# A change to a kernel

A Trainium2 kernel in raw Bass. Each change is traced through the code before it is run; then its result is given, and at the end why.

## The inputs

From the reference program:

~~~python
D_MODEL = 1024
BATCH = 1
SEQ = 512
DEPTH = 2
DEC_BATCH = 1
DEC_SEQ = 32
PAST_LEN = 1024
CHUNK = 64
KEY_BLOCK = 16
N_AB = (DEPTH + 1) // 2
N_C = DEPTH // 2
D_A = D_MODEL
P_A = 64
H_A = D_A // P_A
N_A = 128
G_A = 2
CONV_K = 4
CONV_DIM_A = D_A + 2 * G_A * N_A
H_B = 4
DK_B = D_MODEL // 2 // H_B
DV_B = D_MODEL // H_B
GLA_LOWRANK = 16
GLA_GATE_NORM = 16.0
HGRN_EXPAND = 128
H_C = D_MODEL // HGRN_EXPAND
DK_C = HGRN_EXPAND
DV_C = D_MODEL // H_C
D_C = H_C * DK_C
D_FF = 2816
EPS = 1e-6
TINY = 1e-30
IN_AB = D_A + CONV_DIM_A + H_A + 2 * H_B * DK_B + 2 * H_B * DV_B + GLA_LOWRANK
IN_C = 2 * D_C + 2 * H_C * DV_C
F32 = jnp.float32
kernel_name = 'hybrid_ssd_gla_hgrn2_macaron_stream'
~~~

The reference program's inputs, by name, type and shape:

~~~text
x_prompt: float32 [1, 512, 1024]
x_sample: float32 [1, 32, 1024]
state_ssm: float32 [1, 1, 16, 64, 128]
state_conv: float32 [1, 1, 3, 1536]
state_gla: float32 [1, 1, 4, 128, 256]
state_hgrn: float32 [1, 1, 8, 128, 128]
norm_ffn1: float32 [2, 1024]
ffn1_w_gu: float32 [2, 1024, 5632]
ffn1_w_down: float32 [2, 2816, 1024]
norm_mix: float32 [2, 1024]
ab_w_in: float32 [1, 1024, 5664]
ssm_conv_w: float32 [1, 4, 1536]
ssm_conv_b: float32 [1, 1536]
ssm_dt_bias: float32 [1, 16]
ssm_a_log: float32 [1, 16]
ssm_d: float32 [1, 16]
ssm_norm_w: float32 [1, 1024]
gla_w_gk: float32 [1, 16, 512]
gla_b_gk: float32 [1, 512]
gla_norm_w: float32 [1, 256]
ab_w_out: float32 [1, 2048, 1024]
c_w_in: float32 [1, 1024, 4096]
hgrn_lb_logits: float32 [1, 1024]
hgrn_norm_w: float32 [1, 128]
c_w_out: float32 [1, 1024, 1024]
norm_ffn2: float32 [2, 1024]
ffn2_w_gu: float32 [2, 1024, 5632]
ffn2_w_down: float32 [2, 2816, 1024]
norm_final: float32 [1024]
~~~

## The kernel

This version passes the check below. Parts that the changes do not touch are left out, as marked.

~~~python
from contextlib import ExitStack
import concourse.bass as bass
from concourse import mybir
F = mybir.dt.float32
FR = mybir.dt.float32r
I32 = mybir.dt.int32
ALU = mybir.AluOpType
ACT = mybir.ActivationFunctionType
ds = bass.ds
P = 128
D = 1024
KT = D // P
# ... lines 13 to 18 stand in the diff
FF = 2816
FT = FF // P
GROUPS = [(0, 12), (12, 10)]
# ... lines 22 to 35 left out
OPEN = 5
ORDER = [OPEN] + list(range(OPEN)) + list(range(OPEN + 1, KT))
# ... lines 38 to 43 left out
        for g, (_, nf) in enumerate(GROUPS):
# ... lines 45 to 64 left out
def build(nc, a, o):
    phases, unit_rows = dense_plan()
    plan = {name: (u, n, k) for name, u, n, k in phases}
    with ExitStack() as ctx:
        def sem(name):
            return ctx.enter_context(nc.semaphore(name))
        def at(name, shape, offset, dt=F):
            return nc.alloc_sbuf_tensor_at(name, [P] + list(shape), dt, offset=offset)
        def place(name, shape, where, dt=F):
            off, n = where[0], 4
            for s in shape:
                n *= s
            where[0] += (n + 63) // 64 * 64
            assert where[0] <= nc.sbuf_usable_end, (name, where[0], nc.sbuf_usable_end)
# ... lines 79 to 86 stand in the diff
        whi = [place(f"whi{s}", [12, P], w, FR) for s in range(2)]
        wlo_at = [w[0] + s * 12 * P * 4 for s in range(2)]
        wlo = [place(f"wlo{s}", [12, P], w, FR) for s in range(2)]
        RS = place("RS", [T], w)
        LR = place("LR", [T], w)
        HSS = at("HSS", [D], w[0])
        SQ = place("SQ", [T], w)
        ACC = place("ACC", [T], w)
        assert 2 * T >= D
# ... lines 96 to 103 left out
        free = w[0]
        w = [free]
        xin = place("xin", [NC + 1, D], w)
        rows = place("rows", [3, P], w)
        SSQ = place("SSQ", [NC + 1], w)
        RCOL = place("RCOL", [NC + 1], w)
        DG = place("DG", [NC + 1, P], w)
# ... lines 111 to 135 stand in the diff
        SZ = place("SZ", [2, T], w)
        XE = [place(f"XE{b}", [TP + 2 * (TS + 3)], w) for b in range(2)]
# ... lines 138 to 141 left out
        HIO = at("HIO", [KT, P], h0_at)
# ... lines 143 to 163 left out
        def scan_memory(tag, start, nv):
# ... lines 165 to 173 left out
            m["rh"], m["rm"] = LR, ACC
            m["si"] = at(tag + "si", [nv * P], raw_at[2] + 8 * P * 4)
# ... lines 176 to 181 left out
            return m
        GM = scan_memory("g_", keep_ab, 2)
# ... lines 184 to 200 stand in the diff
            return x[:, ds(m, 1), :].rearrange("p a t -> p (a t)")
        names = """hi_ready lo_ready unit_done pair_read consts_made vec_psum vec_ready x_psum h_ready
            xh_ready xl_ready sq_ready acc_done ms_ready rs_ready gate_scaled silu_done act_made ah_ready al_ready
# ... lines 204 to 206 left out
            y_weighted yh_ready yl_ready h0_psum h0_landed h0_ready hout_copied hout_stored scan_consts_made st_ready gk_psum pre_act forget_made clamped logs_made q_made g_taken far_placed att_ready last_done last_read b_ready e1_ready
            kd_exp kd_ready gk_read tree_diff tree_exp tree_made turned turned_read level_psum level_placed
            kv_psum s_ready o_psum o_copied o_mean o_rstd o_scaled oh_ready head_out s0_landed sp_stored ss_stored
            g_scaled gs_ready go_made goh_ready gol_ready squares_added gate_weights_clear gate_weights_landed step_exp yt_psum yt_copied x_cleared first_rows rows_late vec_late late_ready rs_col rs_diag rs_psum yf_ready y_col y_rs y_scaled ya_scaled""".split()
        S = {n: sem(n) for n in names}
# ... lines 212 to 223 left out
        def loop(e, lo, hi, body):
            if hi - lo >= 2:
                with engines[e].Fori(lo, hi) as i:
                    body(i)
            elif hi - lo == 1:
                body(lo)
        block = ctx.enter_context(nc.Block())
        @block.sync
        def _(sp):
# ... lines 233 to 298 left out
            def decay_rows(j):
                if j:
                    sp.wait_ge(S["y_psum"], j)
                sp.dma_start(LM[:, :, :, :].rearrange("p e c t -> p e (c t)"),
                             cum_rows[2 * j:2 * j + 2, 0:TP].unsqueeze(0).broadcast_to([P, 2, TP])).then_inc(S["lm_landed"], 16)
# ... lines 304 to 309 left out
            for b in range(2 * KT):
                col = (COL_XBC, COL_Z)[b % 2] + b // 2 * P
                load(u0 + b, (u0 + b) % 4, win[:, :, col:col + P], KT).then_inc(raw_landed[(u0 + b) % 4], 16)
                if b == 1:
# ... lines 314 to 317 left out
                    sp.dma_start(LMS[0:TS, :, :], cum_rows[:, TP:T].unsqueeze(0).broadcast_to([TS, HA, TS])).then_inc(S["lms_landed"], 16)
# ... lines 319 to 331 left out
            for n, (dst, src) in enumerate(((o["ssm_p"], HIO), (o["ssm_s"], HSIO))):
                sp.wait_ge(S["hout_copied"], n + 1)
                for e in range(2):
                    sp.dma_start(dst.rearrange(ssm, e=2)[e * PA:(e + 1) * PA], src[e * PA:(e + 1) * PA, :, :]).then_inc(S["hout_stored"], 16)
# ... lines 336 to 355 left out
            for k, c in enumerate((0, 1, 2, NC)):
                sp.wait_ge(S["y_scaled"], k + 1)
                dst = o["y_p"][0, c * CH:(c + 1) * CH, :] if c < NC else o["y_s"][0]
                sp.dma_start(dst, yout[0:CH if c < NC else TS, c, :]).then_inc(y_stored, 16)
# ... lines 360 to 363 left out
        def _(pool):
# ... lines 365 to 404 left out
            pool.wait_ge(S["unit_done"], plan["ab_heads"][0] + CREDIT)
# ... lines 406 to 410 left out
        def _(act):
# ... lines 412 to 414 left out
            def hi(ps, i, k):
# ... lines 416 to 419 left out
                A(whi[ps % 2][:, 0:k, :], raw[ps % 4][:, 0:k, :], ACT.Copy).then_inc(S["hi_ready"], 1)
            def run(name, evac, begun=False):
                u0, n, k = plan[name]
                steps = max(n // 4, 1)
                def body(i, skip=False):
                    for b in range(min(4, n)):
                        if b or not skip:
                            hi(u0 + b + 2, i, k)
                        evac(i, b)
                if begun:
                    body(0, True)
                loop("act", 1 if begun else 0, steps - 1, body)
                i = steps - 1
                for b in range(min(4, n)):
                    ahead = u0 + 4 * i + b + 2
                    if ahead < len(unit_rows):
                        hi(ahead, 0, unit_rows[ahead])
                    evac(i, b)
            def x_high(e, m, turn, final=False):
                hold("act", S["h_ready"], turn + (e * KT + 1))
                if not final:
                    A(tile(XH, m), tile(H, m), ACT.Copy, scale=vec[:, ds(m + NORM_COL[e], 1)]).then_inc(S["xh_ready"], 1)
            def x_square(e, m, turn):
                hold("act", S["acc_done"], turn + (9 * e - 8))
                A(SQ[:, :], tile(H, m), ACT.Square).then_inc(S["sq_ready"], 1)
# ... lines 445 to 447 left out
            def rms(e, name=None):
# ... lines 449 to 457 left out
                A(RS[:, :], LR[:, :], ACT.Exp, scale=-0.5).then_inc(S["rs_ready"], 1)
            hidden = [0]
            def ffn(tag, e, name=None, final=False):
                for g, (f0, nf) in enumerate(GROUPS):
                    base = hidden[0]
                    def up(i, b):
                        if b % 2 == 0:
                            hold("act", S["gate_scaled"], 2 * i + (base + b // 2 + 1))
                            A(TG[:, :], TG[:, :], ACT.Silu).then_inc(S["silu_done"], 1)
                        else:
                            hold("act", S["act_made"], 2 * i + (base + b // 2 + 1))
                            A(tile(AH, 2 * i + b // 2), AV[:, :], ACT.Copy).then_inc(S["ah_ready"], 1)
# ... lines 470 to 480 left out
            def last_outs(name, e):
# ... lines 482 to 498 left out
                A(yout[:, 3, :], yout[:, 3, :], ACT.Copy, scale=YRS[:, 3:4]).then_inc(S["ya_scaled"], 1)
# ... lines 500 to 507 left out
            def first_x(m):
                act.wait_ge(S["h_ready"], m + 1)
                A(XH[:, m, :], H[:, m, :], ACT.Copy, scale=vec[:, V_F1 + m:V_F1 + m + 1]).then_inc(S["xh_ready"], 1)
            def first_w(u):
                act.wait_ge(raw_landed[u], 16)
                A(whi[u][:, 0:KT, :], raw[u][:, 0:KT, :], ACT.Copy).then_inc(S["hi_ready"], 1)
# ... lines 514 to 538 left out
            A(RCOL[:, :], RCOL[:, :], ACT.Exp, scale=-0.5).then_inc(S["rs_col"], 1)
            hi(2, 0, KT)
            act.wait_ge(S["rs_psum"], 1)
            A(RS[:, :], PM[:, 0:2, :].rearrange("p s t -> p (s t)")[:, 0:T], ACT.Copy).then_inc(S["rs_ready"], 1)
# ... lines 543 to 552 left out
            ub, ux, uy = plan["ab_bc"][0], plan["ab_xz"][0], plan["ab_outy0"][0]
# ... lines 554 to 565 left out
            def first_tap(k):
                act.wait_ge(S["row_placed"], k + 1)
                act.drain()
                A(XLAST[:, 0:6 * NXT].rearrange("p (s r c) -> p c s r", s=2, r=3)[:, CONV[k], :, :],
                  XE[k % 2][:, TP:TP + 2 * (TS + 3)].rearrange("p (s r) -> p s r", s=2)[:, :, 0:3], ACT.Copy).then_inc(S["last_rows"], 1)
                A(CV[k % 2][:, :], XE[k % 2][:, 0:T + 3], ACT.Identity, scale=vec[:, V_CW + CONV[k]:V_CW + CONV[k] + 1],
                  bias=vec[:, V_CB + CONV[k]:V_CB + CONV[k] + 1]).then_inc(S["first_tap"], 1)
            def conv_silu(k):
                dst = BC[:, k, :] if k < 4 else XX[:, k % 2, :]
                act.wait_ge(S["conv_ready"], k + 1)
                A(dst[:, 0:TP], CV[k % 2][:, 0:TP], ACT.Silu)
                A(dst[:, TP:T], CV[k % 2][:, TP + 3:T + 3], ACT.Silu).then_inc(S["xc_ready"], 1)
# ... lines 578 to 604 left out
            def decays(j):
                A(LM[:, :, :, :], LM[:, :, :, :], ACT.Exp, scale=-1.0).then_inc(S["lm_exp"], 1)
# ... lines 607 to 627 left out
            def y_rstd(g):
# ... lines 629 to 631 left out
                A(RY[:, :], RY[:, :], ACT.Exp, scale=-0.5).then_inc(S["y_rstd"], 1)
            def y_high(m):
                act.wait_ge(S["y_weighted"], m + 1)
                A(YH[:, m, :], Y[:, m, :], ACT.Copy).then_inc(S["yh_ready"], 1)
# ... lines 636 to 714 left out
            def heads(name, nh, m, g0, scale, t0):
# ... lines 716 to 726 left out
                def store_states(j):
                    dst = lambda which: o[state_name + which][0, 0][j:j + 1, :, :].rearrange("h k v -> k (h v)")
                    act.dma_start(dst("_p"), m["s"][:, NC - 1, :]).then_inc(S["sp_stored"], 16)
                    act.dma_start(dst("_s"), m["s"][:, NC, :]).then_inc(S["ss_stored"], 16)
# ... lines 731 to 762 left out
                def decay(j):
                    act.wait_ge(S["b_ready"], j + g0 + 1)
                    A(e1[:, :], bw[:, :], ACT.Exp, scale=scale).then_inc(S["e1_ready"], 1)
                def end_decay(j):
                    for c in range(NC + 1):
                        t0, t1 = c * CH, (c + 1) * CH if c < NC else T
# ... lines 769 to 771 left out
                def exps(j, lo, up):
                    for n in range(lo, up):
                        act.wait_ge(S["tree_diff"], (LV - 2) * (j + g0) + (n + 1))
                        t = TP if n < 2 else T
                        A(m["xl"][:, n, 0:t], m["xl"][:, n, 0:t], ACT.Exp, scale=scale).then_inc(S["tree_exp"], 1)
# ... lines 777 to 781 left out
                def turned(j):
                    act.wait_ge(S["turned"], (nv + 1) * (j + 1) + t0)
                    for v in range(nv + 1):
                        if v < nv:
                            dst = m["vt"][:, :, v * P:(v + 1) * P]
                            A(dst[:, 0:NC, :], PM[:, 2 * v, :].rearrange("p (c k) -> p c k", c=NC), ACT.Copy)
                            A(dst[:, NC, :], PM[:, 2 * v + 1, 0:P], ACT.Copy)
                        else:
                            A(m["kt"][:, 0:3, :], PM[:, 1, P:4 * P].rearrange("p (c k) -> p c k", c=3), ACT.Copy)
                            rest = PM[:, 3, P:3 * P].rearrange("p (c k) -> p c k", c=2) if gla else PM[:, 2:4, HT:HT + P]
                            A(m["kt"][:, 3:NC + 1, :], rest, ACT.Copy)
                    act.drain().then_inc(S["turned_read"], 1)
                def far(j):
# ... lines 795 to 797 left out
                    for e in range(2):
                        at0 = 64 * e
# ... lines 800 to 818 left out
                def rstd(j):
                    act.wait_ge(S["o_mean"], j + g0 + 1)
                    if not gla and j + 1 < nh:
                        act.wait_ge(S["turned"], (nv + 1) * (j + 2) + t0)
                    A(two(m["rh"][:, :]), PM[:, 0:2, 0:HT] if gla else PM[:, 2:4, 0:HT], ACT.Ln, scale=1.0 / (nv * P), bias=eps[:, 0:1])
                    act.drain()
                    A(m["rh"][:, :], m["rh"][:, :], ACT.Exp, scale=-0.5).then_inc(S["o_rstd"], 1)
                def out_hi(j):
                    if not gla:
                        act.wait_ge(S["o_scaled"], j + 1)
                        A(COH[:, j, :], m["o"][:, 0, :], ACT.Copy).then_inc(S["oh_ready"], 1)
# ... lines 830 to 900 left out
            def gated_hi(m):
                act.wait_ge(S["go_made"], m + 1)
                A(GOH[:, m, :], ON[:, m, :], ACT.Copy).then_inc(S["goh_ready"], 1)
# ... lines 904 to 934 left out
            def last_hgrn():
# ... lines 936 to 954 left out
                def square(turn):
                    act.wait_ge(S["acc_done"], max(turn - 1, 0) + (9 * 5 - 8))
                    A((SQ, CM["e1"])[turn % 2][:, :], H[:, ORDER[turn], :], ACT.Square).then_inc(S["sq_ready"], 1)
# ... lines 958 to 988 left out
        def _(dve):
            TT, STT, TSC = dve.tensor_tensor, dve.scalar_tensor_tensor, dve.tensor_scalar
            def lo(u):
                k = unit_rows[u]
                dve.wait_ge(S["hi_ready"], u + 1)
                TT(wlo[u % 2][:, 0:k, :], raw[u % 4][:, 0:k, :],
                   whi[u % 2][:, 0:k, :].bitcast(F), ALU.subtract).then_inc(S["lo_ready"], 1)
            def lo_ahead(u0, b, i, k, last):
# ... lines 997 to 1003 left out
                TT(wlo[u % 2][:, 0:k, :], raw[u % 4][:, 0:k, :],
                   whi[u % 2][:, 0:k, :].bitcast(F), ALU.subtract).then_inc(S["lo_ready"], 1)
            def run(name, evac):
                u0, n, k = plan[name]
                def body(i, last=False):
                    for b in range(4):
                        hold("dve", S["unit_done"], 4 * i + (u0 + b + 1 + CREDIT))
                        evac(4 * i + b, u0 + b, b)
                        lo_ahead(u0, b, i, k, last)
                loop("dve", 0, n // 4 - 1, body)
                body(n // 4 - 1, True)
# ... lines 1015 to 1021 left out
            def x_low(e, m, turn):
                hold("dve", S["xh_ready"], turn + (e * KT + 1))
                STT(tile(XL, m), tile(H, m), vec[:, ds(m + NORM_COL[e], 1)], tile(XH, m).bitcast(F),
                    ALU.mult, ALU.subtract).then_inc(S["xl_ready"], 1)
            def sum_square(e, turn):
                hold("dve", S["sq_ready"], turn + (e * KT - 7))
                TT(ACC[:, :], ACC[:, :], SQ[:, :], ALU.add)
                dve.drain().then_inc(S["acc_done"], 1)
            def x_out(e, m, final=False):
                if not final:
                    x_low(e, m, m)
                sum_square(e, m)
# ... lines 1034 to 1042 stand in the diff
                        if final:
                            if m >= 2:
                                dve.wait_ge(S["yt_psum"], m - 1)
                            TSC(YF[:, m % 2, :], H[:, m, :], vec[:, V_FIN + m:V_FIN + m + 1], None, ALU.mult).then_inc(S["yf_ready"], 1)
                        x_out(e, m, final)
                return evac
            hidden = [0]
            def ffn(tag, e, final=False, begun=False):
                if not begun:
                    lo(plan[f"{tag}_up0"][0] + 2)
                dve.wait_ge(S["rs_ready"], e)
                for g, (f0, nf) in enumerate(GROUPS):
# ... lines 1055 to 1065 stand in the diff
                            for b in range(2):
                                hold("dve", S["unit_done"], 4 * i + (u0 + 2 * t + b + 1 + CREDIT))
                                up(None, u0 + b, b)
# ... lines 1069 to 1071 left out
                            TT(AV[:, :], TG[:, :], TU[:, :], ALU.mult).then_inc(S["act_made"], 1)
                            dve.drain()
                            hold("dve", S["ah_ready"], 2 * i + (base + t + 1))
                            TT(tile(AL, 2 * i + t), AV[:, :], tile(AH, 2 * i + t).bitcast(F), ALU.subtract).then_inc(S["al_ready"], 1)
# ... lines 1076 to 1091 left out
            dve.sem_inc(S["pair_read"], CREDIT)
# ... lines 1093 to 1126 left out
            dve.memset(XE[0][:, 0:3], 0.0)
            dve.memset(XE[1][:, 0:3], 0.0)
# ... lines 1129 to 1132 left out
            def small(m, ps, b):
                TT(two(DTG[0:64, :]), pair(ps)[0:64], two(RS[0:64, :]), ALU.mult)
                dve.drain().then_inc(S["pair_read"], 1)
                dve.sem_inc(S["dt_in"], 1)
# ... lines 1137 to 1147 stand in the diff
                lo(ps + 2)
            def taps(k):
                e, cv = XE[k % 2], CV[k % 2]
                dve.wait_ge(S["first_tap"], k + 1)
                for n in range(1, 4):
                    col = V_CW + CONV[k] + NXT * n
                    last = STT(cv[:, :], e[:, n:n + T + 3], vec[:, col:col + 1], cv[:, :], ALU.mult, ALU.add)
# ... lines 1155 to 1157 left out
            def gate_row(m):
                ps = ux + 2 * m + 1
                dve.wait_ge(S["unit_done"], ps + 1 + CREDIT)
                TT(two(SZ[:, m % 2, :]), pair(ps), two(RS[:, :]), ALU.mult).then_inc(S["z_scaled"], 1)
                dve.drain().then_inc(S["pair_read"], 1)
# ... lines 1163 to 1170 left out
            def dt_plus():
                dve.wait_ge(S["dt_exp"], 1)
                TSC(U, E_, 1.0, None, ALU.add).then_inc(S["dt_plus"], 1)
# ... lines 1174 to 1279 left out
            def y_low(m):
                dve.wait_ge(S["yh_ready"], m + 1)
                TT(YL[:, m, :], Y[:, m, :], YH[:, m, :].bitcast(F), ALU.subtract).then_inc(S["yl_ready"], 1)
            def part(b):
                dve.wait_ge(S["unit_done"], uy + b + 1 + CREDIT)
# ... lines 1285 to 1363 left out
            def heads(name, nh, m, g0, weights, first, t0):
# ... lines 1365 to 1368 left out
                scale = 1.0 / 16.0
# ... lines 1370 to 1375 left out
                def units(h, b):
                    dve.wait_ge(S["unit_done"], 4 * h + (u0 + b + 1 + CREDIT))
                    if gla:
                        dst = (q_of(h), k_of(h), m["vw"][:, 0, 0:T], m["vw"][:, 1, 0:T])[b]
                        v = b - 2
                    else:
                        dst = (m["qr"][:, :], m["fr"][:, 0, :], m["vw"][:, 0, 0:T], m["gr"][:, :])[b]
                        v = 0 if b == 2 else -1
                    if v >= 0 and h:
                        dve.wait_ge(S["turned"], t0 + (nv + 1) * (h - 1) + v + 1)
# ... lines 1386 to 1389 left out
                    if gla and b == 0:
                        STT(two(dst), pair(u0 + b), float(P) ** -0.5, two(RS[:, :]), ALU.mult, ALU.mult).then_inc(S["st_ready"], 1)
                    else:
                        TT(two(dst), pair(u0 + b), two(RS[:, :]), ALU.mult).then_inc(S["st_ready"], 1)
                    dve.drain().then_inc(S["pair_read"], 1)
# ... lines 1395 to 1452 left out
                def add_squares(j):
                    if gla:
                        dve.wait_ge(S["o_copied"], j + 1)
                        TT(m["sq"][:, 0, :], m["sq"][:, 0, :], m["sq"][:, 1, :], ALU.add).then_inc(S["squares_added"], 1)
# ... lines 1457 to 1480 left out
                def out(j):
                    dve.wait_ge(S["o_rstd"], j + g0 + 1)
                    for v in range(nv):
                        dst = ON[:, 2 * j + v, :] if gla else m["o"][:, v, :]
# ... lines 1485 to 1510 left out
                dve.wait_ge(S["scan_consts_made"], first)
# ... lines 1512 to 1561 left out
            def gate(m):
                dve.wait_ge(S["unit_done"], plan["ab_g"][0] + m + 1 + CREDIT)
                TT(two(GG[:, m % 2, :]), pair(plan["ab_g"][0] + m), two(RS[:, :]), ALU.mult).then_inc(S["g_scaled"], 1)
                dve.drain().then_inc(S["pair_read"], 1)
# ... lines 1566 to 1569 left out
            def gated_lo(m):
                dve.wait_ge(S["goh_ready"], m + 1)
                TT(GOL[:, m, :], ON[:, m, :], GOH[:, m, :].bitcast(F), ALU.subtract).then_inc(S["gol_ready"], 1)
# ... lines 1573 to 1616 left out
            def last_hgrn():
                u0 = plan["c_open"][0]
                def part(m):
                    dve.wait_ge(S["unit_done"], u0 + m + 1 + CREDIT)
                    STT(two(H[:, m, :]), pair(u0 + m), 1.0, two(H[:, m, :]), ALU.mult, ALU.add)
                    dve.drain().then_inc(S["pair_read"], 1)
# ... lines 1623 to 1642 left out
                def whole(m, ps):
                    dve.wait_ge(S["unit_done"], ps + 1 + CREDIT)
                    residual(5, 1.0, False)(m, ps, 0)
                    dve.sem_inc(S["h_ready"], 1)
                def last_row(m):
                    if m < OPEN - 1:
                        dve.wait_ge(S["last_done"], m + 1)
                    else:
                        dve.wait_ge(S["unit_done"], plan["c_last"][0] + 1 + CREDIT)
                    STT(two(H[:, m, :]), PM[:, 2 * (m % 2):2 * (m % 2) + 2, 0:HT], 1.0, two(H[:, m, :]), ALU.mult, ALU.add)
                    dve.drain().then_inc(S["last_read" if m < OPEN - 1 else "pair_read"], 1)
# ... lines 1654 to 1699 left out
            TSC(LB[:, 3, :], LB[:, 2, :], -1.0, 1.0, ALU.mult, ALU.add)
# ... lines 1701 to 1703 left out
            ffn("l1f2", 6, final=True)
            dve.wait_ge(S["y_rs"], 1)
            for c in (0, 1, 2, NC):
                n = CH if c < NC else TS
                TSC(yout[0:n, c, :], yout[0:n, c, :], YRS[0:n, c:c + 1], None, ALU.mult).then_inc(S["y_scaled"], 1)
# ... lines 1709 to 1748 stand in the diff
                def before(p, r):
                    if p < 2:
                        pe.wait_ge((hs, ls)[p], (hbase, lbase)[p] + r + 1)
                return before
            def mean_square(e):
                pe.wait_ge(S["acc_done"], 9 * e)
                for s in range(2):
                    last = mm(PM[:, s, 0:HT], ones[:, :], ACC[:, s * HT:(s + 1) * HT], start=True, stop=True)
                last.then_inc(S["ms_ready"], 1)
            def x_parts(e):
                return parts_of(S["xh_ready"], S["xl_ready"], e * KT, e * KT)
            hidden = [0]
            def turn_out(m):
# ... lines 1762 to 1766 left out
                    pe.transpose(PM[:, b, c * P:(c + 1) * P], YF[:, m % 2, c * CH:(c + 1) * CH], ident[:, :])
                pe.transpose(PM[0:TS, b + 1, 0:P], YF[:, m % 2, TP:T], ident[:, :]).then_inc(S["yt_psum"], 1)
# ... lines 1769 to 1786 stand in the diff
            for n in range(WARM):
                pe.transpose(PD[:, 0, 0:P], ident[:, :], ident[:, :])
            pe.wait_ge(S["first_rows"], 16)
            mm(PD[:, 2, 0:16], rows[0:16, 0, :], ident[0:16, 0:16], start=True, stop=True).then_inc(S["vec_psum"], 1)
            pe.wait_ge(S["x_cleared"], 1)
            def turn_x(m):
# ... lines 1793 to 1801 left out
                mm(PM[:, b + 1, 0:TS], xin[:, NC, m * P:(m + 1) * P], ident[:, 0:TS], start=True, stop=True).then_inc(S["x_psum"], 1)
            def high_rows(u, r):
                if r == 0:
# ... lines 1805 to 1819 stand in the diff
                pe.wait_ge(S["h_ready"], KT)
                pe.wait_ge(S["rs_diag"], 1)
                for c in range(NC):
                    mm(PM[:, 0, c * P:(c + 1) * P], ones[:, :], DG[:, c, :], start=True, stop=True)
                mm(PM[:, 1, 0:TS], ones[0:TS, :], DG[0:TS, NC, 0:TS], start=True, stop=True).then_inc(S["rs_psum"], 1)
# ... lines 1825 to 1846 left out
                high_rows(1, r)
            low_rows(0, 6, KT)
# ... lines 1849 to 1871 stand in the diff
                for m in range(KT):
                    last = pe.transpose(PM[:, m // 4, (m % 4) * P:(m % 4 + 1) * P], H0[:, m, :], ident[:, :])
                last.then_inc(S["h0_psum"], 1)
            def dt_turn():
                pe.wait_ge(S["dt_in"], 1)
                for c in range(NC + 1):
                    t1 = min((c + 1) * CH, T)
                    last = mm(PM[0:t1 - c * CH, 2, c * HA:(c + 1) * HA], DTG[0:HA, c * CH:t1], ident[0:HA, 0:HA], start=True, stop=True)
                last.then_inc(S["dt_turned"], 1)
            def dt_sums():
# ... lines 1882 to 1885 left out
                mm(PM[:, 3, n + NC * HA:2 * n], ones[0:TS, :], dta[0:TS, NC, :], start=True, stop=True).then_inc(S["dct_psum"], 1)
# ... lines 1887 to 1915 left out
            def turn(j):
# ... lines 1917 to 1921 left out
                pe.transpose(PM[0:TS, 3, 0:P], XX[:, j % 2, TP:T], ident[:, :]).then_inc(S["x_turned"], 1)
            def products(j):
# ... lines 1924 to 1926 left out
                mm(PM[:, 3, 0:P], BT[:, NC, j // 4, :], XDE[:, NC, :], start=True, stop=True).then_inc(S["bx_psum"], 1)
            def mean(g):
                pe.wait_ge(S["y_summed"], 3 * g + 3)
                mm(PM[:, 0, :], ones[:, :], SQY[:, 0, 0:TP], start=True, stop=True)
                mm(PM[:, 1, 0:TS], ones[:, :], SQY[:, 0, TP:T], start=True, stop=True).then_inc(S["y_mean"], 1)
# ... lines 1932 to 1999 left out
            pe.transpose(PM[:, 1, P:2 * P], XLAST[:, :], ident[:, :])
            mean(1)
# ... lines 2002 to 2008 stand in the diff
                gla = nv == 2
                vt, kt, att, ac, s, si = (m[x] for x in ("vt", "kt", "att", "ac", "s", "si"))
                def logits(j):
                    if gla:
                        if j:
                            pe.wait_ge(S["gk_read"], j)
                        for e in range(2):
                            last = mm(PM[:, 2 + e, 512 - HT:512], WGK[0:64, j * P:(j + 1) * P], DTG[0:64, e * HT:(e + 1) * HT], start=True, stop=True)
                        last.then_inc(S["gk_psum"], 1)
                def turns(j):
# ... lines 2019 to 2022 left out
                    for v in range(nv):
# ... lines 2024 to 2026 left out
                        pe.transpose(PM[:, 2 * v + 1, 0:P], m["vw"][:, v, TP:TPAD], ident[:, :]).then_inc(S["turned"], 1)
# ... lines 2028 to 2030 left out
                    for c in range(3, NC + 1):
                        dst = PM[:, 3, (c - 2) * P:(c - 1) * P] if gla else PM[:, c - 1, HT:HT + P]
                        last = pe.transpose(dst, m["kd"][:, c * CH:(c + 1) * CH], ident[:, :])
                    last.then_inc(S["turned"], 1)
                def level(j, n):
# ... lines 2036 to 2045 left out
                    else:
                        l = m["xl"][:, n, :] if n < LV - 2 else m["kw"][:, j % 2, :]
                        r = m["xl"][:, n, :] if n < LV - 1 else m["qw"][:, j % 2, :]
                        bank, at0 = 2 + (n - 2) // 3, 160 * ((n - 2) % 3)
# ... lines 2050 to 2077 left out
                def squares(j):
# ... lines 2079 to 2081 left out
                    for e in range(2):
                        last = mm(PM[:, e if gla else 2 + e, 0:HT], ones[:, :], m["sq"][:, 0, e * HT:(e + 1) * HT], start=True, stop=True)
# ... lines 2084 to 2089 left out
                        level(j, n)
                def tree_end(j):
                    for n in range(5, LV):
# ... lines 2093 to 2105 stand in the diff
                    if gla:
                        part(h, 0, 0, KT)
                        if h >= 2:
# ... lines 2109 to 2131 left out
                    outputs(h - 1, h + 1)
                rows(nh, 4, 0, 5)
# ... lines 2134 to 2161 stand in the diff
                    pe.wait_ge(S["lo_ready"], ps + 1 + CREDIT)
                if q >= 2:
                    pe.wait_ge(S["last_read"], q - 1)
                for p, (wt, x) in enumerate(((whi, COH), (whi, COL), (wlo, COH))):
                    for e in range(2):
                        last = mm(PM[:, 2 * (q % 2) + e, 0:HT], wt[ps % 2][:, q, :], x[:, KT - 1, e * HT:(e + 1) * HT],
                                  start=(p == 0), stop=(p == 2))
                last.then_inc(S["last_done" if q < OPEN - 1 else "unit_done"], 1)
# ... lines 2170 to 2179 stand in the diff
            for c in range(NC + 1):
                n = CH if c < NC else TS
                last = mm(PD[0:n, 0, c:c + 1], ACC[:, c * CH:c * CH + n], ones[:, 0:1], start=True, stop=True)
# ... lines 2183 to 2205 left out
~~~

## The check

Each version is built for the chip and then run in the instruction-level simulator with its race detector on. The run must end, and the outputs must be finite and agree with the reference within bounds. A version can fail by a data race, a semaphore race, a deadlock, NaN or inf, wrong values, a read of memory that it has not written, or a refusal by the build. The simulator fills memory that was never written with NaN and refuses most reads of bytes that still belong to an earlier tile.

## Change 1, to the kernel above

~~~diff
--- before.py
+++ after.py
@@ -13,6 +13,10 @@
 TP, TS = 512, 32
 T = TP + TS
 HT = T // 2
+FRONT = 288
+REST = T - FRONT
+def JOINED(name):
+    return "up" in name or "down" in name
 CH = 128
 NC = TP // CH
 TPAD = TP + CH
@@ -79,8 +83,8 @@
             return at(name, shape, off, dt)
         w = [(nc.sbuf_base + 63) // 64 * 64]
         H = place("H", [KT, T], w)
-        XH = place("XH", [KT, T], w, FR)
-        XL = place("XL", [KT, T], w, FR)
+        XB = place("XB", [2, KT, T], w, FR)
+        XH, XL = XB[:, 0], XB[:, 1]
         raw_at = [w[0] + s * 12 * P * 4 for s in range(4)]
         raw = [place(f"raw{s}", [12, P], w) for s in range(4)]
         whi_at = [w[0] + s * 12 * P * 4 for s in range(2)]
@@ -111,25 +115,26 @@
         SQX = place("SQX", [D], w)
         WIDE = place("WIDE", [5, P], w)
         w = [free]
-        AH = place("AH", [12, T], w, FR)
-        AL = place("AL", [12, T], w, FR)
+        AB = place("AB", [2, 12, T], w, FR)
+        AH, AL = AB[:, 0], AB[:, 1]
         TG = place("TG", [T], w)
         TU = place("TU", [T], w)
         AV = place("AV", [T], w)
         YF = place("YF", [2, T], w)
         yout = place("yout", [NC + 1, D], w)
         YRS = place("YRS", [NC + 1], w)
+        RT = place("RT", [REST], w)
         w = [free]
         DTG = place("DTG", [T], w)
         WGK = place("WGK", [512], w)
         keep_ab = w[0]
         yh_at = w[0]
-        YH = place("YH", [KT, T], w, FR)
+        YB = place("YB", [2, KT, T], w, FR)
+        YH, YL = YB[:, 0], YB[:, 1]
         DTK = at("DTK", [7, NC + 1, HA], yh_at)
         ROWS = at("ROWS", [T], yh_at + T * 4)
         SQY = at("SQY", [2, T], yh_at + 4 * T * 4)
-        yl_at = w[0]
-        YL = place("YL", [KT, T], w, FR)
+        yl_at = yh_at + KT * T * 4
         Y = at("Y", [KT, T], yl_at)
         BC = place("BC", [4, T], w)
         XX = place("XX", [2, T], w)
@@ -184,17 +189,27 @@
         w = [GM["end"]]
         ON = place("ON", [KT, T], w)
         GG = place("GG", [2, T], w)
-        GOH = at("GOH", [KT, T], GM["xl_at"], FR)
-        GOL = at("GOL", [KT, T], GM["qw_at"], FR)
+        GOB = at("GOB", [2, KT, T], GM["xl_at"], FR)
+        GOH, GOL = GOB[:, 0], GOB[:, 1]
+        assert GM["qw_at"] == GM["xl_at"] + KT * T * 4
         CM = scan_memory("c_", free, 1)
         w = [CM["end"]]
-        COH = place("COH", [KT, T], w, FR)
-        COL = place("COL", [KT, T], w, FR)
+        COB = place("COB", [2, KT, T], w, FR)
+        COH, COL = COB[:, 0], COB[:, 1]
         PD = ctx.enter_context(nc.psum_tensor("PD", [P, 4, 512], F))
         PM = ctx.enter_context(nc.psum_tensor("PM", [P, 4, 512], F))
         cum_rows = nc.dram_tensor("cum_rows", (HA, T), F, kind="Internal").ap()
+        PDF = PD[:, :, :].rearrange("p b c -> p (b c)")
+        def line(b):
+            at0 = 1024 * (b % 2) + 512 - FRONT
+            return PDF[:, at0:at0 + T]
+        def rests(b):
+            at0 = 1024 * (b % 2) + 512
+            return PDF[:, at0:at0 + 2 * REST].rearrange("p (s t) -> p s t", s=2)
+        def joined(ps):
+            return any(u <= ps < u + n for name, (u, n, k) in plan.items() if JOINED(name))
         def pair(b):
-            return PD[:, 2 * (b % 2):2 * (b % 2) + 2, 0:HT]
+            return line(b).rearrange("p (s t) -> p s t", s=2)
         def two(x):
             return x.rearrange("p (s t) -> p s t", s=2)
         def tile(x, m):
@@ -1034,9 +1049,19 @@
             def clear_acc():
                 dve.memset(ACC[:, :], 0.0)
                 dve.drain().then_inc(S["acc_done"], 1)
+            def scaled_sum(dst, ps):
+                TT(dst, line(ps), RS[:, :], ALU.mult)
+                TT(RT[:, :], rests(ps)[:, 1, :], RS[:, FRONT:T], ALU.mult)
+                dve.drain().then_inc(S["pair_read"], 1)
+                TT(dst[:, FRONT:T], dst[:, FRONT:T], RT[:, :], ALU.add)
+                return dve.drain()
             def residual(e, scale, with_x, final=False):
                 def evac(m, ps, b):
                     STT(two(tile(H, m)), pair(ps), scale, two(tile(H, m)), ALU.mult, ALU.add)
+                    if joined(ps):
+                        dve.drain()
+                        h = tile(H, m)[:, FRONT:T]
+                        STT(h, rests(ps)[:, 1, :], scale, h, ALU.mult, ALU.add)
                     dve.drain().then_inc(S["pair_read"], 1)
                     if with_x:
                         dve.sem_inc(S["h_ready"], 1)
@@ -1055,11 +1080,9 @@
                     base = hidden[0]
                     def up(u, ps, b):
                         if b == 0:
-                            TT(two(TG[:, :]), pair(ps), two(RS[:, :]), ALU.mult).then_inc(S["gate_scaled"], 1)
-                            dve.drain().then_inc(S["pair_read"], 1)
+                            scaled_sum(TG[:, :], ps).then_inc(S["gate_scaled"], 1)
                             return
-                        TT(two(TU[:, :]), pair(ps), two(RS[:, :]), ALU.mult)
-                        dve.drain().then_inc(S["pair_read"], 1)
+                        scaled_sum(TU[:, :], ps)
                     u0, n, k = plan[f"{tag}_up{g}"]
                     def body(i, last=False, skip=False):
                         for t in range(2):
@@ -1137,11 +1160,10 @@
             run_low("ab_small", small, 1)
             ub, ux, uy = plan["ab_bc"][0], plan["ab_xz"][0], plan["ab_outy0"][0]
             def row(k, ps):
-                e, s0, s1 = XE[k % 2], PD[:, 2 * (ps % 2), :], PD[:, 2 * (ps % 2) + 1, :]
+                e, out = XE[k % 2], line(ps)
                 dve.wait_ge(S["unit_done"], ps + 1 + CREDIT)
-                TT(e[:, 3:3 + HT], s0[:, 0:HT], RS[:, 0:HT], ALU.mult)
-                TT(e[:, 3 + HT:3 + TP], s1[:, 0:TP - HT], RS[:, HT:TP], ALU.mult)
-                TT(e[:, TP + 6:T + 6], s1[:, TP - HT:HT], RS[:, TP:T], ALU.mult)
+                TT(e[:, 3:3 + TP], out[:, 0:TP], RS[:, 0:TP], ALU.mult)
+                TT(e[:, TP + 6:T + 6], out[:, TP:T], RS[:, TP:T], ALU.mult)
                 dve.tensor_copy(e[:, TP + 3:TP + 6], cst[:, :].rearrange("p (r c) -> p c r", r=3)[:, CONV[k], :])
                 dve.drain().then_inc(S["pair_read"], 1)
                 dve.sem_inc(S["row_placed"], 1)
@@ -1709,40 +1731,51 @@
         @block.tensor
         def _(pe):
             mm = pe.matmul
-            def unit(ps, i, k, rh, rl, before=None, order=None):
+            def row_products(ps, r, x, first, final, before=None):
+                out = line(ps)
+                front, rest = out[:, 0:FRONT], out[:, FRONT:T]
+                hi, lo = whi[ps % 2][:, r, :], wlo[ps % 2][:, r, :]
+                if before:
+                    before(0)
+                mm(front, hi, x[:, 0, r, 0:FRONT], start=first, stop=False)
+                if joined(ps):
+                    if before:
+                        before(1)
+                    mm(rests(ps), hi, x[:, :, r, FRONT:T], start=first, stop=False)
+                else:
+                    mm(rest, hi, x[:, 0, r, FRONT:T], start=first, stop=False)
+                    if before:
+                        before(1)
+                    mm(rest, hi, x[:, 1, r, FRONT:T], start=False, stop=False)
+                mm(front, hi, x[:, 1, r, 0:FRONT], start=False, stop=False)
+                mm(front, lo, x[:, 0, r, 0:FRONT], start=False, stop=final)
+                return mm(rest, lo, x[:, 0, r, FRONT:T], start=False, stop=final)
+            def unit(ps, i, k, x, before=None, order=None):
                 hold("pe", S["lo_ready"], 2 * i + (ps + 1 + CREDIT))
                 hold("pe", S["pair_read"], 2 * i + (ps - 1 + CREDIT))
                 for q, r in enumerate(order or range(k)):
-                    for p, (wt, x) in enumerate(((whi, rh), (whi, rl), (wlo, rh))):
-                        if before:
-                            before(p, q)
-                        for s in range(2):
-                            last = mm(PD[:, 2 * (ps % 2) + s, 0:HT], wt[ps % 2][:, r, :], x[:, r, s * HT:(s + 1) * HT],
-                                      start=(p == 0 and q == 0), stop=(p == 2 and q == k - 1))
+                    last = row_products(ps, r, x, q == 0, q == k - 1, before and (lambda p: before(p, q)))
                 last.then_inc(S["unit_done"], 1)
-            def run(name, rh, rl, before=None, after_first=None, order=None):
+            def run(name, x, before=None, after_first=None, order=None):
                 u0, n, k = plan[name]
-                unit(u0, 0, k, rh, rl, before, order)
+                unit(u0, 0, k, x, before, order)
                 if after_first:
-                    unit_rows(u0 + 1, 0, 3, k, rh, rl)
+                    unit_rows(u0 + 1, 0, 3, k, x)
                     after_first()
-                    unit_rows(u0 + 1, 3, k, k, rh, rl)
-                    run_rest(name, rh, rl)
+                    unit_rows(u0 + 1, 3, k, k, x)
+                    run_rest(name, x)
                 elif n > 1:
-                    unit(u0 + 1, 0, k, rh, rl)
-                    run_rest(name, rh, rl)
-            def run_rest(name, rh, rl):
+                    unit(u0 + 1, 0, k, x)
+                    run_rest(name, x)
+            def run_rest(name, x):
                 u0, n, k = plan[name]
-                loop("pe", 1, n // 2, lambda i: (unit(u0, i, k, rh, rl), unit(u0 + 1, i, k, rh, rl)))
-            def unit_rows(ps, r0, r1, k, rh, rl):
+                loop("pe", 1, n // 2, lambda i: (unit(u0, i, k, x), unit(u0 + 1, i, k, x)))
+            def unit_rows(ps, r0, r1, k, x):
                 if r0 == 0:
                     pe.wait_ge(S["lo_ready"], ps + 1 + CREDIT)
                     pe.wait_ge(S["pair_read"], ps - 1 + CREDIT)
                 for r in range(r0, r1):
-                    for p, (wt, x) in enumerate(((whi, rh), (whi, rl), (wlo, rh))):
-                        for s in range(2):
-                            last = mm(PD[:, 2 * (ps % 2) + s, 0:HT], wt[ps % 2][:, r, :], x[:, r, s * HT:(s + 1) * HT],
-                                      start=(p == 0 and r == 0), stop=(p == 2 and r == k - 1))
+                    last = row_products(ps, r, x, r == 0, r == k - 1)
                 if r1 == k:
                     last.then_inc(S["unit_done"], 1)
             def parts_of(hs, ls, hbase, lbase):
@@ -1769,18 +1802,18 @@
             def ffn(tag, e, start=0, final=False):
                 for g, (_, nf) in list(enumerate(GROUPS))[start:]:
                     if g == 0:
-                        run(f"{tag}_up{g}", XH, XL, x_parts(e), lambda: mean_square(e), ORDER if tag == "l1f2" else None)
+                        run(f"{tag}_up{g}", XB, x_parts(e), lambda: mean_square(e), ORDER if tag == "l1f2" else None)
                     else:
-                        run(f"{tag}_up{g}", XH, XL)
+                        run(f"{tag}_up{g}", XB)
                     before = parts_of(S["ah_ready"], S["al_ready"], hidden[0], hidden[0])
                     if g and final:
                         u0 = plan[f"{tag}_down{g}"][0]
                         for m in range(KT):
-                            unit(u0 + m, 0, nf, AH, AL, None if m else before)
+                            unit(u0 + m, 0, nf, AB, None if m else before)
                             if m:
                                 turn_out(m - 1)
                     else:
-                        run(f"{tag}_down{g}", AH, AL, before)
+                        run(f"{tag}_down{g}", AB, before)
                     hidden[0] += nf
             pe.sem_inc(S["unit_done"], CREDIT)
             pe.wait_ge(S["consts_made"], 2)
@@ -1805,15 +1838,15 @@
                     pe.wait_ge(S["hi_ready"], u + 1)
                 pe.wait_ge(S["xh_ready"], r + 1)
                 pe.wait_ge(S["xl_ready"], r + 1)
-                for p, x in enumerate((XH, XL)):
-                    for s in range(2):
-                        mm(PD[:, 2 * u + s, 0:HT], whi[u][:, r, :], x[:, r, s * HT:(s + 1) * HT], start=(p == 0 and r == 0), stop=False)
+                mm(line(u)[:, 0:FRONT], whi[u][:, r, :], XH[:, r, 0:FRONT], start=r == 0, stop=False)
+                mm(rests(u), whi[u][:, r, :], XB[:, :, r, FRONT:T], start=r == 0, stop=False)
+                mm(line(u)[:, 0:FRONT], whi[u][:, r, :], XL[:, r, 0:FRONT], start=False, stop=False)
             def low_rows(u, r0, r1):
                 if r0 == 0:
                     pe.wait_ge(S["lo_ready"], u + 1 + CREDIT)
                 for r in range(r0, r1):
-                    for s in range(2):
-                        last = mm(PD[:, 2 * u + s, 0:HT], wlo[u][:, r, :], XH[:, r, s * HT:(s + 1) * HT], start=False, stop=(r == KT - 1))
+                    for t0, t1 in ((0, FRONT), (FRONT, T)):
+                        last = mm(line(u)[:, t0:t1], wlo[u][:, r, :], XH[:, r, t0:t1], start=False, stop=(r == KT - 1))
                 if r1 == KT:
                     last.then_inc(S["unit_done"], 1)
             def rms_columns():
@@ -1849,23 +1882,23 @@
             rms_columns()
             low_rows(1, 0, KT)
             late_rows()
-            run_rest("l0f1_up0", XH, XL)
-            run("l0f1_down0", AH, AL, parts_of(S["ah_ready"], S["al_ready"], 0, 0))
+            run_rest("l0f1_up0", XB)
+            run("l0f1_down0", AB, parts_of(S["ah_ready"], S["al_ready"], 0, 0))
             hidden[0] += GROUPS[0][1]
             ffn("l0f1", 0, 1)
-            run("ab_small", XH, XL, x_parts(1))
+            run("ab_small", XB, x_parts(1))
             mean_square(1)
             ub, ux, uy = plan["ab_bc"][0], plan["ab_xz"][0], plan["ab_outy0"][0]
             def bc_rows(k, r0, r1):
-                unit_rows(ub + k, r0, r1, KT, XH, XL)
+                unit_rows(ub + k, r0, r1, KT, XB)
             def x_rows(m, r0, r1):
-                unit_rows(ux + 2 * m, r0, r1, KT, XH, XL)
+                unit_rows(ux + 2 * m, r0, r1, KT, XB)
             def z_rows(m, r0, r1):
-                unit_rows(ux + 2 * m + 1, r0, r1, KT, XH, XL)
+                unit_rows(ux + 2 * m + 1, r0, r1, KT, XB)
             def out_rows(b, r0, r1, first=False):
                 if first:
                     pe.wait_ge(S["yl_ready"], r1)
-                unit_rows(uy + b, r0, r1, 4, YH, YL)
+                unit_rows(uy + b, r0, r1, 4, YB)
             def first_states():
                 pe.wait_ge(S["rows_copied"], 1)
                 pe.wait_ge(S["h0_landed"], 32)
@@ -2002,7 +2035,7 @@
             out_rows(6, 0, 4)
             state_turn(1)
             out_rows(7, 0, 4)
-            run("ab_outy1", YH[:, 4:KT, :], YL[:, 4:KT, :], parts_of(S["yh_ready"], S["yl_ready"], 4, 4))
+            run("ab_outy1", YB[:, :, 4:KT, :], parts_of(S["yh_ready"], S["yl_ready"], 4, 4))
             def heads(name, nh, m, g0, t0, rows, before=None, after_first=None):
                 u0 = plan[name][0]
                 nv = m["nv"]
@@ -2093,13 +2126,13 @@
                         level(j, n)
                     products(j)
                 def own(h, b, r0, r1):
-                    unit_rows(u0 + 4 * h + b, r0, r1, KT, XH, XL)
-                unit(u0, 0, KT, XH, XL, before)
+                    unit_rows(u0 + 4 * h + b, r0, r1, KT, XB)
+                unit(u0, 0, KT, XB, before)
                 if after_first:
                     after_first()
                 logits(0)
                 for b in range(1, 4):
-                    unit(u0 + b, 0, KT, XH, XL)
+                    unit(u0 + b, 0, KT, XB)
                 logits(1)
                 for h in range(1, nh + 1):
                     part = own if h < nh else rows
@@ -2134,28 +2167,28 @@
                 squares(nh - 1)
                 rows(nh, 4, 5, KT)
             def gate_rows(h, b, r0, r1):
-                unit_rows(plan["ab_g"][0] + b, r0, r1, KT, XH, XL)
+                unit_rows(plan["ab_g"][0] + b, r0, r1, KT, XB)
             def open_rows(h, b, r0, r1):
                 r1 = min(r1, KT - 1)
                 if r0 < r1:
                     if r0 < KT - 2:
                         split = min(r1, KT - 2)
-                        unit_rows(plan["c_open"][0] + b, r0, split, KT - 1, COH, COL)
+                        unit_rows(plan["c_open"][0] + b, r0, split, KT - 1, COB)
                         r0 = split
                     if r0 < r1:
                         pe.wait_ge(S["head_out"], 4 + KT)
-                        unit_rows(plan["c_open"][0] + b, r0, r1, KT - 1, COH, COL)
+                        unit_rows(plan["c_open"][0] + b, r0, r1, KT - 1, COB)
             heads("ab_heads", 4, GM, 0, 0, gate_rows, None, lambda: (pe.wait_ge(S["hout_copied"], 2), pe.wait_ge(S["gate_weights_landed"], 16)))
             for b in range(5, KT):
                 gate_rows(4, b, 0, KT)
-            run("ab_outo", GOH, GOL, parts_of(S["goh_ready"], S["gol_ready"], 0, 0))
+            run("ab_outo", GOB, parts_of(S["goh_ready"], S["gol_ready"], 0, 0))
             ffn("l0f2", 2)
             ffn("l1f1", 3)
             heads("c_heads", 8, CM, 4, 12, open_rows, x_parts(4), lambda: mean_square(4))
             ps = plan["c_first"][0]
-            unit_rows(ps, 0, KT - 1, KT, COH, COL)
+            unit_rows(ps, 0, KT - 1, KT, COB)
             pe.wait_ge(S["head_out"], 4 + KT + 1)
-            unit_rows(ps, KT - 1, KT, KT, COH, COL)
+            unit_rows(ps, KT - 1, KT, KT, COB)
             def last_row(q):
                 ps = plan["c_last"][0]
                 if q == 0:
@@ -2170,10 +2203,10 @@
             for q in range(OPEN - 1):
                 last_row(q)
             ps = plan["c_rest"][0]
-            unit_rows(ps, 0, 2, KT, COH, COL)
+            unit_rows(ps, 0, 2, KT, COB)
             last_row(OPEN - 1)
-            unit_rows(ps, 2, KT, KT, COH, COL)
-            unit_rows(ps + 1, 0, KT, KT, COH, COL)
+            unit_rows(ps, 2, KT, KT, COB)
+            unit_rows(ps + 1, 0, KT, KT, COB)
             ffn("l1f2", 5, 0, True)
             turn_out(KT - 1)
             pe.wait_ge(S["acc_done"], 9 * 6)
~~~

### Trace

1. Hunks in order.
 - Constants FRONT=288, REST=256 and `JOINED`.
 - XH/XL, AH/AL, YH/YL, GOH/GOL and COH/COL become halves of XB, AB, YB, GOB and COB. RT (256 floats) is new. `yl_at` becomes arithmetic.
 - `line`, `rests`, `joined`; `pair` now views columns of PD that cross a bank edge.
 - DVE: `scaled_sum`, a second STT in `residual`, new `up` and new `row`.
 - PE: `row_products`, `unit`, `run`, `run_rest`, `unit_rows`, `high_rows`, `low_rows`, and their callers.

2. PSUM geometry. `at0 = 1024 * (b % 2) + 512 - FRONT` gives 224 for even b and 1248 for odd b.
 - Even `line`: columns 224..767. Front is 224..511 (bank 0), rest is 512..767 (bank 1). Odd: 1248..1535 (bank 2) and 1536..1791 (bank 3).
 - Even `rests`: columns 512..1023, exactly bank 1. Odd: 1536..2047, exactly bank 3.
 - Matmul widths are 288, 256 and 2*256=512. The Trainium skill's PSUM page limits a matmul to one bank and 512 fp32 columns. All three fit.

3. Can a start flag wipe a live sum? For a joined unit with r=0, `mm(front, hi, ..., start=first)` clears bank 0, and `mm(rests(ps), ..., start=first)` clears bank 1 and fills both halves. The later products have start False: xl into front, wlo into front, wlo into `rest`. These columns already have their bits set, so they add. The middle trip r=3 and last trip r=7 have no start. In a non-joined unit, front and rest each start once in separate banks. No matmul with stop=True writes the second half of `rests`; the PSUM page says `last_mm` has no observable effect on hardware, and the wait is on `unit_done` from the last matmul. No partial sum is lost.

4. Products. Front receives hi*xh, hi*xl, lo*xh. In a joined unit the rest half 0 receives hi*xh and lo*xh, and half 1 receives hi*xl. The evacuation must add half 1.
 - `up`: `TT(dst, line(ps), RS)`, then `TT(RT, rests(ps)[:, 1, :], RS[:, FRONT:T])`, then an add over FRONT:T. This is the full sum times RS.
 - `residual`: the second STT adds `rests(ps)[:, 1, :] * scale` to H[FRONT:T] when `joined(ps)`.
 - Is `joined` given the same unit number on both engines? DVE `run` passes `u0 + b`, b 0..3, inside its phase; PE passes u0, u0+1 or u0+m in the same phase. `up` receives `u0 + b`, which has the parity of unit `u0 + 2t + b`. The printed names holding "up" or "down" are only the ffn phases; `whole` calls residual on a c_ unit, where joined is False and PE also adds xl into `rest`. The sides agree.

5. DVE hazards. Could the second TT read stale bytes? In `scaled_sum` both TTs are followed by `dve.drain().then_inc(S["pair_read"], 1)` before the add reads dst and RT. The PSUM reads end before that increment, so PE may refill the pair. The final returned drain carries `gate_scaled` for TG; TU's final drain precedes the AV multiply. In `residual` a drain separates the STTs, and `pair_read` and `h_ready` follow the last drain. Each `up` still gives one `pair_read`, and `gate_scaled` one per gate: for the 12-row group, 24 and 12. The SBUF operands all start at partition 0, so the quadrant hang does not apply. Each instruction has a single PSUM tensor input.

6. Evacuations crossing banks. `pair` gives 224..495 and 496..767 on even units. VectorE may read several PSUM banks in one instruction, as the advanced page of the Trainium skill says. No new engine pairing arises, because the same two banks belong to the unit until `pair_read`.
 - `row`: out[0:512] goes to e[3:515], out[512:544] to e[518:550]; columns 515..517 come from the copy. These are the same bytes as before.

7. PE waits. `before(0)` precedes the first xh read. In joined units `before(1)` precedes the combined read of both halves; in the others it precedes the first xl read. The `before and (lambda p: before(p, q))` closure is called in the same trip, so q is right. With ORDER, q indexes arrival and r indexes the row; start q==0 and stop q==7. `high_rows` waits for both xh and xl before all its matmuls. `low_rows` adds lo*xh to both parts and signals at r==7.
 - `open_rows` uses k=7: r=0 starts and r=6 raises `unit_done`. `ab_outy1` passes `YB[:, :, 4:KT, :]` with k=4, rows 0..3, and waits on counts from 4.

8. Other PD users. Warm transposes write bank 0 before unit 0 starts there. `PD[:, 2, 0:16]` is read to form vec, which xh needs before `high_rows` runs. The closing `PD[0:n, 0, c:c+1]` follows `acc_done`, behind the last evacuation. `late_rows` is left out, so its columns cannot be checked.

9. SBUF views. KT*T*4=17408 is a multiple of 64, so XL, YL and COL keep their offsets, and `yl_at` is yh_at+17408 as before. AB's half is 26112 bytes, also a multiple of 64. GOB needs `qw_at == xl_at + 17408`; the allocation lines are left out. One guess is six xl rows plus two kw rows, 8*2176=17408, which would fit the assert without proving it.

10. Whose bytes does RT take? From `free`: AB 52224, three T rows 6528, YF 4352, yout 20480, YRS 64. RT occupies 83648..84671. The xin group ends at 31360, below it. RT runs in every ffn, while YF and yout serve only the last one. Could a state load or scan constant be placed there during an earlier ffn? The loads and pool lines are left out; among the printed waits, the pool's `unit_done` wait on `ab_heads` comes after l0f1. No printed line writes there during an ffn. Growth is 1024 bytes and the total cannot be formed.

11. Weighing. Bank placement, flags, sums and counts all close. The riskiest new access is the 512-column `mm(rests(ps), ...)` with its half 1; it closes by `rests` covering one exact bank and by both evacuations adding that half before `pair_read`. Remaining doubt lies in RT's overlay and the GOB assert. The forecast is a pass.

Verdict before the run: it passes the check (chance of passing: 77 in 100).

### Result

The version passed the check. It also gave the right result on a Trainium2 chip.

## Why change 1 passed

A near version read memory that it had not written, or went out of bounds:

~~~text
RuntimeError: Attempt to read data for sbuf tensor XB_52 (id: 9) accessed memory that's potentially conflicting with
  - XH_50 (line 76, 
~~~

From that version to this one:

~~~diff
--- before.py
+++ after.py
@@ -84,7 +84,6 @@
         w = [(nc.sbuf_base + 63) // 64 * 64]
         H = place("H", [KT, T], w)
-        XH = place("XH", [KT, T], w, FR)
-        XL = place("XL", [KT, T], w, FR)
-        XB = at("XB", [2, KT, T], w[0] - 2 * KT * T * 4, FR)
+        XB = place("XB", [2, KT, T], w, FR)
+        XH, XL = XB[:, 0], XB[:, 1]
         raw_at = [w[0] + s * 12 * P * 4 for s in range(4)]
         raw = [place(f"raw{s}", [12, P], w) for s in range(4)]
@@ -117,7 +116,6 @@
         WIDE = place("WIDE", [5, P], w)
         w = [free]
-        AH = place("AH", [12, T], w, FR)
-        AL = place("AL", [12, T], w, FR)
-        AB = at("AB", [2, 12, T], free, FR)
+        AB = place("AB", [2, 12, T], w, FR)
+        AH, AL = AB[:, 0], AB[:, 1]
         TG = place("TG", [T], w)
         TU = place("TU", [T], w)
@@ -132,12 +130,10 @@
         keep_ab = w[0]
         yh_at = w[0]
-        YH = place("YH", [KT, T], w, FR)
+        YB = place("YB", [2, KT, T], w, FR)
+        YH, YL = YB[:, 0], YB[:, 1]
         DTK = at("DTK", [7, NC + 1, HA], yh_at)
         ROWS = at("ROWS", [T], yh_at + T * 4)
         SQY = at("SQY", [2, T], yh_at + 4 * T * 4)
-        yl_at = w[0]
-        YL = place("YL", [KT, T], w, FR)
-        YB = at("YB", [2, KT, T], yh_at, FR)
-        assert yl_at == yh_at + KT * T * 4
+        yl_at = yh_at + KT * T * 4
         Y = at("Y", [KT, T], yl_at)
         BC = place("BC", [4, T], w)
@@ -194,14 +190,11 @@
         ON = place("ON", [KT, T], w)
         GG = place("GG", [2, T], w)
-        GOH = at("GOH", [KT, T], GM["xl_at"], FR)
-        GOL = at("GOL", [KT, T], GM["qw_at"], FR)
         GOB = at("GOB", [2, KT, T], GM["xl_at"], FR)
+        GOH, GOL = GOB[:, 0], GOB[:, 1]
         assert GM["qw_at"] == GM["xl_at"] + KT * T * 4
         CM = scan_memory("c_", free, 1)
         w = [CM["end"]]
-        cob_at = w[0]
-        COH = place("COH", [KT, T], w, FR)
-        COL = place("COL", [KT, T], w, FR)
-        COB = at("COB", [2, KT, T], cob_at, FR)
+        COB = place("COB", [2, KT, T], w, FR)
+        COH, COL = COB[:, 0], COB[:, 1]
         PD = ctx.enter_context(nc.psum_tensor("PD", [P, 4, 512], F))
         PM = ctx.enter_context(nc.psum_tensor("PM", [P, 4, 512], F))
~~~

The easiest place to break is the joined read: `mm(rests(ps), hi, x[:, :, r, FRONT:T], ...)` takes high and low rows through one operand, while other instructions write them as XH and XL. The lines `XB = place("XB", [2, KT, T], w, FR)` and `XH, XL = XB[:, 0], XB[:, 1]` keep it right. A write through either view is a write to XB, the tensor that is read.

The near version placed XH and XL as tensors of their own and laid XB over them with `at(...)`. Its message names a read of XB conflicting with XH. The addresses agreed; the owner of the bytes did not. That ownership rule comes from the message and the stated check. AB, YB, GOB and COB got the same cure, though the visible message names only XB and XH. No chip run of the near version is shown.

The arithmetic holds too. For an even unit, front is columns 224..511 of bank 0 and `rests` is 512..1023, all of bank 1. This meets the Trainium skill's PSUM rule of one bank and at most 512 fp32 columns per matmul. `start=first` opens each bank once. The second half holds only high weight times low input. `scaled_sum` reads it into RT before `pair_read` and adds RT to `dst` after it; the second `STT` in `residual` reads and adds it before `pair_read`.

The trace in hindsight. The forecast was right. Steps 2 to 4 decided it: banks, start flags and the added second half all recount correctly. Step 9 checked offsets but never asked under which tensor the bytes were written, the point on which the near version failed. Step 7 is false in "waits on counts from 4": `hbase + r + 1` with base 4 and r=0 makes the first wait 5. Step 11 is false in "both evacuations adding that half before `pair_read`": `scaled_sum` only reads the half before `pair_read` and adds it afterwards from RT, as step 5 says. Step 3's "last trip r=7" holds only for units of eight rows; the down units have 12 or 10 rows and end at r=11 or r=9, also without a start.

Step 9's "six xl rows plus two kw rows" was a guess from left-out allocations, and a wrong one: seven xl rows and one gw row lie there; the build settles that the assert holds. Step 10 rested on left-out loads for RT's bytes, and step 8 left `late_rows` open. The passing check and chip run showed no failure from either.

To carry over. When one instruction starts to read two buffers as a single operand, check that their writers use views of the very tensor being read, since most reads of bytes last written under another name fail this simulator's ownership check, even at equal addresses.
